# A change to a kernel

A Trainium2 kernel in Tile. Each change is traced through the code before it is run; then its result is given, and at the end why.

## The inputs

From the reference program:

~~~python
D_MODEL = 1024
BATCH = 1
SEQ = 1024
DEPTH = 1
D_RNN = D_MODEL
RNN_BLOCKS = 8
RNN_BLOCK_W = D_RNN // RNN_BLOCKS
CONV_RNN = 4
RG_LRU_C = 8.0
DIFF_HEADS = 4
DIFF_HEAD_DIM = 64
DIFF_QK = DIFF_HEADS * 2 * DIFF_HEAD_DIM
DIFF_WIDTH = DIFF_HEADS * 2 * DIFF_HEAD_DIM
FOX_HEADS = 8
FOX_HEAD_DIM = 64
FOX_WIDTH = FOX_HEADS * FOX_HEAD_DIM
N_BUCKETS = 32
MAX_EXACT = N_BUCKETS // 2
MAX_DISTANCE = 128
Q_BLOCK = 128
D_FF = ((8 * D_MODEL // 3 + 127) // 128) * 128
CONV_FFN = 3
N_BRANCH = 3
EPS = 1e-6
IN_WIDTHS = (D_RNN, D_RNN, DIFF_QK, DIFF_QK, DIFF_WIDTH, FOX_WIDTH, FOX_WIDTH, FOX_WIDTH, FOX_HEADS, N_BRANCH * D_MODEL)
N_IN = int(sum(IN_WIDTHS))
IN_SPLITS = tuple(int(v) for v in np.cumsum(IN_WIDTHS)[:-1])
MIX_WIDTH = 2 * D_MODEL
SSD_WIDTH = MIX_WIDTH // 2
SSD_HEAD_DIM = 64
SSD_HEADS = SSD_WIDTH // SSD_HEAD_DIM
SSD_GROUPS = 2
SSD_HEADS_PER_GROUP = SSD_HEADS // SSD_GROUPS
SSD_STATE = 128
SSD_CONV = 4
SSD_CHUNK = 128
HGRN_WIDTH = MIX_WIDTH // 4
def setup_inputs(seed=0):
    out = dict(first_inputs(seed))
    for name, value in second_inputs(seed + 1).items():
        if name != "x":
            out[name + "_2"] = value
    return out
def setup_inputs(seed=0):
    import zlib
    import numpy as np
    out = dict(_drawn_inputs(seed))
    spreads = {}
    factors = {'rg_b_r': 64.0,
     'rg_b_i': 55.795,
     'diff_lq1': 8.0,
     'diff_subln_g': 4.408,
     'gate_b': 8.0,
     'norm2_g': 4.648,
     'ffn_conv_b': 4.464,
     'ssd_d_2': 2.671}
    for name, (base, spread) in spreads.items():
        noise = np.random.default_rng([zlib.crc32(name.encode()), seed]).standard_normal(out[name].shape)
        drawn = base * np.exp(spread * noise) if base else spread * noise
        out[name] = __import__('jax').numpy.asarray(drawn.astype(out[name].dtype))
    for name, factor in factors.items():
        out[name] = (out[name] * factor).astype(out[name].dtype)
    return out
~~~

## The kernel

This version passes the check below. Parts that the changes do not touch are left out, as marked.

~~~python
import math
from contextlib import ExitStack, contextmanager
from itertools import chain, islice
import numpy as np
import concourse.bass as bass
import concourse.tile as tile
from concourse import mybir
F32 = mybir.dt.float32
F32R = mybir.dt.float32r
I32 = mybir.dt.int32
AF = mybir.ActivationFunctionType
ALU = mybir.AluOpType
AX = mybir.AxisListType
PSUM = bass.MemoryType.PSUM
DRAM = bass.MemoryType.DRAM
P = 128
T = 1024
NT = 8
D = 1024
# ... lines 20 to 31 left out
        return math.trunc(v / q) * q
    a = cut(math.pi / 2, 11)
    b = cut(math.pi / 2 - a, 11)
    return a, b, math.pi / 2 - a - b
def constants():
    i = np.arange(P)
    oh = np.zeros((32, T), np.float32)
    for n in range(T):
        oh[bucket(T - 1 - n), n] = 1.0
    mk = np.zeros((7, P, P), np.int32)
    for lv in range(7):
        b = 64 >> lv
        mk[lv] = (i[:, None] // (2 * b) == i[None, :] // (2 * b)) & (i[:, None] % (2 * b) < b) & (i[None, :] % (2 * b) >= b)
    eye = np.eye(P, dtype=np.float32)
    return {
        "ident": eye,
        "onehot": oh,
        "flip": np.ascontiguousarray(eye[::-1]),
        "cmask": np.where(i[:, None] >= i[None, :], 0.0, 1e30).astype(np.float32),
        "hmask": mk,
        "triu": np.where(i[:, None] <= i[None, :], 0.0, -3e38).astype(np.float32),
    }
class K:
    def __init__(s, tc, I, C, ctx):
        s.tc, s.nc, s.I, s.C, s.ctx = tc, tc.nc, I, C, ctx
        pool = lambda name, bufs, **k: ctx.enter_context(tc.tile_pool(name=name, bufs=bufs, **k))
        s.cst = pool("cst", 1)
        s.small = pool("small", 4)
# ... lines 60 to 84 stand in the diff
        for c in main:
            owed += c * ratio
            while owed > 0:
                got = next(fill, None)
                if got is None:
                    break
                owed -= got
        for _ in fill:
            pass
    def consts(s):
        nc = s.nc
        s.ident = s.cst.tile([P, P], F32, name="ident")
        s.mh = s.cst.tile([P, 1], F32, name="mh")
        nc.gpsimd.memset(s.mh, -0.5)
        s.one = s.cst.tile([P, 1], F32, name="one")
        nc.gpsimd.memset(s.one, 1.0)
    VEC = [
        ("rnn_conv_w", 32), ("rnn_conv_b", 8), ("rg_b_r", 8), ("rg_b_i", 8), ("rg_a", 8),
        ("gate_b", 24), ("diff_subln_g", 1),
        ("ffn_conv_w", 132), ("ffn_conv_b", 44),
        ("ssd_conv_w_2", 48), ("ssd_conv_b_2", 12), ("ssd_norm_w_2", 8), ("hgrn_norm_w_2", 4),
        ("s5_norm_w_2", 4), ("hgrn_lower_bounds_2", 4), ("s5_glu_b_2", 8), ("s5_d_2", 4),
    ]
    def vectors(s, vp):
        nc = s.nc
        rows = sum(r for _, r in s.VEC)
        nb = (rows + P - 1) // P
        s.cv = s.cst.tile([P, nb * P], F32, name="cv")
        s.col = {}
        raw = vp.tile([P, nb, P], F32, name="vraw")
        nc.gpsimd.memset(raw, 0.0)
        at = 0
# ... lines 117 to 128 left out
        for b in range(nb):
            t = s.tt()
# ... lines 131 to 136 left out
        raw = s.wp.tile(shape, F32, name=s.nm("wr"), tag="wr", bufs=s.NW[0])
        s.nc.sync.dma_start(out=raw, in_=src)
        return raw
    def wload(s, src, shape, raw=None):
        raw = raw or s.wraw(src, shape)
        hi = s.wp.tile(shape, F32R, name=s.nm("wh"), tag="wh", bufs=s.NW[1])
        lo = s.wp.tile(shape, F32R, name=s.nm("wl"), tag="wl", bufs=s.NW[2])
        return s.split(raw, hi, lo, s.weng)
    NW = (3, 4, 4)
    def wc(s, src, c0, n=P, raw=None):
        return s.wload(src[:, :, c0 : c0 + n], [P, src.shape[1], n], raw)
# ... lines 148 to 162 left out
        ps = ps[:, half * 512 : half * 512 + 512]
# ... lines 164 to 168 left out
    def proj_c(s, ps, w, H, m=P):
# ... lines 170 to 181 left out
    def proj_cy(s, ps, w, H, m=P):
# ... lines 183 to 186 left out
            for f, h, l in ((slice(0, 512), H[0], H[2]), (slice(512, 1024), H[1], H[3])):
                s.mm(ps[:m, f], a, h[:, k, :], k == 0, False)
                s.mm(ps[:m, f], a, l[:, k, :], False, False)
                s.mm(ps[:m, f], b, h[:, k, :], False, k == nk - 1)
            if k % 2:
                yield 2.6
    def proj_t(s, ps, w, H, t):
        h, l = (H[0], H[2]) if t < 4 else (H[1], H[3])
        c = (t % 4) * P
        for i, (k, whi, wlo) in enumerate(w):
            st, sp = i == 0, i == len(w) - 1
            a, b = h[:, k, c : c + P], l[:, k, c : c + P]
            s.mm(ps, a, whi, st, False)
            s.mm(ps, a, wlo, False, False)
            s.mm(ps, b, whi, False, sp)
    def slot(s, b=False, shape=(P, 8, 512)):
        return (s.hb if b else s.hp).tile(list(shape), F32R, name=s.nm("H"), tag="H")
    def newH(s):
        return [s.slot() for _ in range(4)]
    def rstd(s, ss, n, cols=1):
        nc = s.nc
        v = s.small.tile([P, cols], F32, name=s.nm("var"), tag=f"var{cols}")
        r = s.small.tile([P, cols], F32, name=s.nm("rstd"), tag=f"rstd{cols}")
        nc.gpsimd.tensor_scalar(out=v, in0=ss, scalar1=1.0 / n, scalar2=EPS, op0=ALU.mult, op1=ALU.add)
        for c in range(cols):
            nc.gpsimd.tensor_tensor(out=r[:, c : c + 1], in0=v[:, c : c + 1], in1=s.mh, op=ALU.pow)
        return r
    def to_H(s, xn, H, t, new=None):
# ... lines 215 to 221 stand in the diff
            for k in range(n):
                nc.tensor.transpose(ps[:, k * P : (k + 1) * P], xn[:, (k0 + k) * P : (k0 + k + 1) * P], s.ident)
            ps = ps.rearrange("p (k c) -> p k c", c=P)
            o = hi[:, k0 : k0 + n, c : c + P]
            nc.scalar.activation(o, ps, AF.Copy)
            nc.vector.tensor_tensor(out=lo[:, k0 : k0 + n, c : c + P], in0=ps, in1=o.bitcast(F32), op=ALU.subtract)
    def bcast(s, pool, src, n, name, bufs=1):
        t = pool.tile([P, n], F32, name=s.nm(name), tag=name, bufs=bufs)
        s.nc.sync.dma_start(out=t, in_=src.partition_broadcast(P))
        return t
    def norm(s, xt, G, pool, tag="xn", bufs=2):
        nc = s.nc
        xn = pool.tile([P, D], F32, name=s.nm("xn"), tag=tag, bufs=bufs)
        ss = s.sm("ssq")
        nc.scalar.activation(xn, xt, AF.Square, accum_out=ss)
        r = s.rstd(ss, D)
        nc.vector.scalar_tensor_tensor(out=xn, in0=xt, scalar=r, in1=G, op0=ALU.mult, op1=ALU.mult)
        return xn
    def stage_h1(s, p, bias):
        nc = s.nc
        w_in = s.I["w_in"][0].rearrange("(k p) c -> p k c", p=P)
        H = s.newH()
        G = None
        s.pre = []
        for t in range(NT):
            xt = p.tile([P, D], F32, name=s.nm("x"), tag="x", bufs=4)
            nc.sync.dma_start(out=xt, in_=s.I["x"][0, t * P : (t + 1) * P, :])
            if t == 0:
                nc.sync.dma_start(out=s.ident, in_=s.C["ident"])
                G = s.bcast(p, s.I["norm1_g"][0], D, "g1")
            if t == 4:
                s.pre = [(s.pp(), s.wc(w_in, j * P)) for j in range(2)]
            if t in (4, 5):
                s.proj_h(*s.pre[t - 4], H, 0)
            s.to_H(s.norm(xt, G, p, "xn", 4), H, t, s.tt if t > 4 and t % 2 else s.pp)
            if t in (1, 3):
                next(bias, None)
        for ps, w in s.pre:
            s.proj_h(ps, w, H, 1)
        return H
    def gates(s, p, H, out):
        nc = s.nc
        w_in = s.I["w_in"][0].rearrange("(k p) c -> p k c", p=P)
        gb = s.cst.tile([P, 24], F32, name="gbh")
        nc.vector.tensor_scalar(out=gb, in0=s.cv[:, s.col["gate_b"] : s.col["gate_b"] + 24], scalar1=0.5, scalar2=None, op0=ALU.mult)
        for j in range(24):
            w = s.wc(w_in, 5128 + j * P)
            ps = s.pp()
            yield from s.proj_cy(ps, w, H)
            g = p.tile([P, T], F32, name=s.nm("g"), tag="g", bufs=2)
            nc.scalar.activation(g, ps, AF.Tanh, bias=gb[:, j : j + 1], scale=0.5)
            nc.sync.dma_start(out=out[j], in_=g)
            yield 0.0
    def rnn(s, p, H, out, gates):
        nc = s.nc
        w_in = s.I["w_in"][0].rearrange("(k p) c -> p k c", p=P)
        v = lambda n: p.tile([P, 8], F32, name=n, bufs=1)
        av = s.cv[:, s.col["rg_a"] : s.col["rg_a"] + 8]
        sp = s.softplus(av, -1.0, lambda: p.tile([P, 8], F32, name=s.nm("sp"), tag=s.nm("sp")))
        nsp8, sp8 = v("nsp8"), v("sp8")
        nc.vector.tensor_scalar(out=sp8, in0=sp, scalar1=8.0, scalar2=None, op0=ALU.mult)
        nc.vector.tensor_scalar(out=nsp8, in0=sp, scalar1=-8.0, scalar2=None, op0=ALU.mult)
        gw = []
        for n in ("rg_w_r", "rg_w_i"):
            raw = p.tile([P, 8, P], F32, name=n + "raw", tag="a2", bufs=1)
            nc.sync.dma_start(out=raw, in_=s.I[n][0].rearrange("n c d -> c n d"))
            gw.append(s.split(raw, p.tile([P, 8, P], F32R, name=n + "h", bufs=1), p.tile([P, 8, P], F32R, name=n + "l", bufs=1)))
        big = lambda n, b, dt=F32: p.tile([P, T], dt, name=s.nm(n), tag=n, bufs=b)
        def conv(j):
            if j < 2:
                ps = s.pre[j][0]
            else:
                ps = s.pp()
                s.proj_c(ps, s.wc(w_in, j * P), H)
# ... lines 296 to 302 left out
        def ri(j, x):
            res = []
            for (wh, wl), bias in zip(gw, ("rg_b_r", "rg_b_i")):
                ps = s.pp()
# ... lines 307 to 328 left out
        def gate(j, r, h):
            ps = s.pp()
            s.proj_c(ps, s.wc(w_in, 1024 + j * P), H)
# ... lines 332 to 335 left out
        for g in range(5):
# ... lines 337 to 342 left out
            if g == 0:
                for _ in islice(gates, 5):
                    pass
# ... lines 346 to 374 left out
    def lam_and_bias(s, p, TBd):
# ... lines 376 to 382 left out
        for hf in range(2):
            t = s.tt()
# ... lines 385 to 391 left out
        for h in range(4):
# ... lines 393 to 396 left out
            for hf in range(2):
                t = s.tt()
# ... lines 399 to 414 left out
    def qk(s, p, w, H, scale, tag, res):
        nc = s.nc
        ps = s.pp()
# ... lines 418 to 421 left out
        for c, (r, o) in enumerate((halves, halves[::-1])):
            if l is not None:
                nc.scalar.activation(h[o, c, :], ps[r], AF.Copy, scale=scale)
            nc.scalar.activation(h[r, c, :], ps[r], AF.Copy, scale=scale)
            nc.vector.scalar_tensor_tensor(out=h[o, c, :] if l is None else l[r], in0=ps[r], scalar=scale, in1=h[r, c, :].bitcast(F32), op0=ALU.mult, op1=ALU.subtract)
        res.append((h, l))
    def att_proj(s, p, H, u, R):
        w_in = s.I["w_in"][0].rearrange("(k p) c -> p k c", p=P)
        base, i = (2048, u) if u < 4 else (3584, u - 4)
        res = []
        yield from s.qk(p, s.wc(w_in, base + i * P), H, -0.125, "q", res)
        yield from s.qk(p, s.wc(w_in, base + 512 + i * P), H, 1.0, "k", res)
        q, k = res
        if u % 2 == 0:
            s.V = [p.tile([P, NT, P], F32, name=s.nm("v"), tag="v", bufs=3) for _ in range(2)]
            w = s.wt(w_in, base + 1024 + i * P)
            for t in range(0, NT, 2):
                ps = s.pp()
# ... lines 440 to 455 left out
    def transpose_row(s, pt, w, nk):
        nc = s.nc
        for b0 in range(0, nk // P, 4):
            nb = min(4, nk // P - b0)
            t = s.tt()
            for b in range(nb):
                nc.tensor.transpose(t[:, b * P : b * P + P], w[:, (b0 + b) * P : (b0 + b + 1) * P], s.ident)
            t3 = t.rearrange("p (b c) -> p b c", c=P)
            if b0 == 0:
                nc.scalar.activation(pt[:, b0 : b0 + nb, :], t3[:, :nb, :], AF.Copy)
            else:
                nc.vector.tensor_copy(pt[:, b0 : b0 + nb, :], t3[:, :nb, :])
    def sm(s, n):
        return s.small.tile([P, 1], F32, name=s.nm(n), tag=n)
    def diff_steps(s, p, R, u, tb, nlam, g8, out):
        nc = s.nc
        q, k, v = R[u]
        def first(i, res):
            nk = (i + 1) * P
            E, S = [], []
            for c in range(2):
                ps = s.ss()
# ... lines 478 to 491 left out
        def second(i, e, r0, res):
# ... lines 493 to 495 left out
            o = s.tt()
            for b in range(i + 1):
                nc.tensor.matmul(out=o[:, :P], lhsT=pt[:, b, :], rhs=v[:, b, :], start=b == 0, stop=b == i)
            ob = p.tile([P, P], F32, name=s.nm("ob"), tag="ob", bufs=2)
            ssq = s.sm("ssqo")
            nc.scalar.activation(ob, o[:, :P], AF.Square, scale=r0, accum_out=ssq)
            rs = s.rstd(ssq, P)
            nc.vector.tensor_scalar(out=ob, in0=o[:, :P], scalar1=r0, scalar2=rs, op0=ALU.mult, op1=ALU.mult)
            res += [i, ob]
            yield 0.22 * (i + 1)
        def third(i, ob):
            t = s.tt()
            nc.tensor.transpose(t[:, :P], ob, s.ident)
# ... lines 509 to 528 left out
    def fox_forget(s, p, gp, H, out):
        nc = s.nc
        w_in = s.I["w_in"][0].rearrange("(k p) c -> p k c", p=P)
        ps = s.pp()
        s.proj_c(ps, s.wc(w_in, 5120, 8), H, 8)
# ... lines 534 to 539 left out
        rows = d.rearrange("h (c t) -> (h c) t", t=P)
        nc.sync.dma_start(out=d, in_=z)
        parts = wide()[:64].rearrange("p (n t) -> p n t", t=P)
        at = iter(range(NT))
        take = lambda: parts[:, next(at), :]
        x = take()
        nc.sync.dma_start(out=x, in_=rows)
# ... lines 547 to 553 left out
    def fox_steps(s, p, R, u, mask, csum, out):
# ... lines 555 to 557 left out
        for a in range(2):
            nb = p.tile([P, T], F32, name=s.nm("nb"), tag="nb", bufs=2)
            nc.sync.dma_start(out=nb, in_=csum[(u - 4) * 2 + a].partition_broadcast(P))
            nc.vector.tensor_scalar(out=nb, in0=nb, scalar1=-1.0, scalar2=None, op0=ALU.mult)
            NB.append(nb)
        def first(i, out):
            nk = (i + 1) * P
            res = []
            for a in range(2):
                ps = s.ss()
# ... lines 568 to 580 left out
            out += [i, res]
        def second(i, res, out):
            ob = p.tile([P, P], F32, name=s.nm("ob"), tag="ob", bufs=2)
            pts = []
            for e, _ in res:
                pt = p.tile([P, NT, P], F32, name=s.nm("pt"), tag="pt", bufs=2)
                s.transpose_row(pt, e, (i + 1) * P)
                pts.append(pt)
                yield 0.11 * (i + 1)
            o = s.tt()
            for a, (pt, (_, r0)) in enumerate(zip(pts, res)):
                oa = o[:, a * 64 : a * 64 + 64]
                for b in range(i + 1):
                    nc.tensor.matmul(out=oa, lhsT=pt[:, b, :], rhs=v[:, b, a * 64 : a * 64 + 64], start=b == 0, stop=b == i)
                nc.vector.tensor_scalar(out=ob[:, a * 64 : a * 64 + 64], in0=oa, scalar1=r0, scalar2=None, op0=ALU.mult)
                yield 0.22 * (i + 1)
            out += [i, ob]
        def third(i, ob):
            t = s.tt()
            nc.tensor.transpose(t[:, :P], ob, s.ident)
            yT = p.tile([P, P], F32, name=s.nm("yT"), tag="yT", bufs=2)
            nc.scalar.activation(yT, t[:, :P], AF.Copy)
            nc.sync.dma_start(out=out[:, i * P : i * P + P], in_=yT)
        yield from s.stages(first, second, third)
    def stage_branches(s, YR, YD, YF, G, MR, TBd):
        nc = s.nc
        GATES = (4, 3, 4, 2, 4, 3, 3, 0)
        with ExitStack() as x:
# ... lines 609 to 615 stand in the diff
                    s.vectors(vp)
                    for _ in bias:
                        pass
                gates = s.gates(gp, H, G)
# ... lines 620 to 626 stand in the diff
                g8 = c1.tile([P, 1], F32, name="g8")
                nc.vector.tensor_scalar(out=g8, in0=s.vec("diff_subln_g"), scalar1=1.0 - (0.8 - 0.6 * math.exp(0.0)), scalar2=None, op0=ALU.mult)
                p = x.enter_context(s.tc.tile_pool(name="att", bufs=1))
                s.pend = [None, None]
                R = {}
                for _ in s.att_proj(p, H, 0, R):
                    pass
                for u in range(8):
                    if u < 4:
                        tb = p.tile([P, T], F32, name=s.nm("tb"), tag="nb", bufs=2)
                        nc.sync.dma_start(out=tb, in_=TBd[u])
                        main = s.diff_steps(p, R, u, tb, s.nlam, g8, YD[u])
                    else:
                        main = s.fox_steps(p, R, u, mask, csum, YF[u - 4])
                    if u == 7:
                        main = chain(main, s.behind(), s.behind())
                    def fill():
                        if u == 1:
                            yield s.fox_forget(p, gp, H, csum)
                        if u < 7:
                            yield from s.att_proj(p, H, u + 1, R)
                        yield from islice(gates, 5 * GATES[u])
                        if u == 7:
                            yield from s.merge_rnn(gp, G, YR, YD, MR)
                    n = 10.4 * (GATES[u] + (2 if u < 7 else 8) + (2 if u in (1, 3, 5) else 0) + (1 if u == 1 else 0))
                    s.weave(main, fill(), n / (24.0 if u < 4 else 36.0))
    def merge_rnn(s, p, G, YR, YD, MR):
        nc = s.nc
# ... lines 655 to 662 left out
        for d in range(NT):
            w = s.wc(src, d * P)
            g = big()
            nc.sync.dma_start(out=g, in_=G[d])
            ps = s.pp()
# ... lines 668 to 671 left out
    def load_Y(s, p, Y, bufs):
        y4 = [s.slot(False, (P, 2, 4, 512)) for _ in range(2)]
# ... lines 674 to 680 left out
    def merge(s, p, m, G, MR, Yt, YF, M):
        nc = s.nc
        nk = 4
        for b, wn in enumerate(("w_br_diff", "w_br_fox"), 1):
# ... lines 685 to 689 left out
            for d in range(NT):
                w = s.wc(src, d * P)
                g = p.tile([P, T], F32, name=s.nm("gl"), tag="g", bufs=3)
                nc.sync.dma_start(out=g, in_=G[b * 8 + d])
                if b == 1:
                    nc.sync.dma_start(out=m[:, d, :], in_=MR[d])
                ps = s.pp()
# ... lines 697 to 705 left out
    def wout(s, p, M, x2, H):
# ... lines 707 to 711 left out
        for c in range(2):
            w = s.wt(src, c * 256)
            for t in range(0, NT, 4):
                ps = s.pp().rearrange("p (t c) -> p t c", c=256)
# ... lines 716 to 721 left out
        xn = None
        late = []
        for t in range(NT):
            if t < NT:
                ps = s.pp()
# ... lines 727 to 729 left out
            if t:
                if t % 4 == 1:
                    H[t // 4], H[2 + t // 4] = (s.slot() for _ in range(2))
                if t < NT - 1:
                    s.to_H(xn, H, t - 1)
            if t < NT - 2:
                xn = s.norm(x2[:, t, :], G2, p, "g", 3)
            else:
                late.append(s.norm(x2[:, t, :], G2, s.wp, "wr", s.NW[0]))
# ... lines 739 to 742 left out
    def defer(s, H, late):
        def rest(new):
            for t, xn in enumerate(late, NT - len(late)):
                s.to_H(xn, H, t, new)
        s.rest = rest
    def stage_ffn(s, H, x2, x3, H3out=True):
# ... lines 749 to 752 left out
        with ExitStack() as x:
            p = x.enter_context(s.tc.tile_pool(name="ff", bufs=2))
# ... lines 755 to 757 left out
            def ups(g):
                act = s.slot(True, (P, 2, 2, T))
                for j in range(2):
                    f = 2 * g + j
                    U = []
                    for off in (0, NF):
                        ps = s.pp()
                        if f == off:
                            w = s.wc(up, 0, P, s.raw)
                            s.proj_h(ps, w, H, 0)
                            s.rest(s.ss)
                            s.proj_h(ps, w, H, 1)
                        else:
                            s.proj_c(ps, s.wc(up, (off + f) * P), H)
# ... lines 772 to 782 left out
            def downs(gs, acts):
# ... lines 784 to 787 left out
                rows, late = [], []
                for t in range(NT):
                    ps = s.ss()
                    tk = slice(t * P, t * P + P)
                    for j in range(n1 + 1):
                        if last and t > 1 and j == 2:
                            if t % 4 == 2:
                                H3[t // 4], H3[2 + t // 4] = (s.slot() for _ in range(2))
                            s.to_H(rows[t - 2], H3, t - 2)
# ... lines 797 to 805 left out
                    if last:
                        xf = s.norm(x2[:, t, :], Gf, p, "u", 4)
                        nc.sync.dma_start(out=x3[t], in_=xf)
                        if t < NT - 2:
                            rows.append(s.norm(xf, Gp, p, "u", 4))
                        else:
                            late.append(s.norm(xf, Gp, s.wp, "wr", s.NW[0]))
# ... lines 813 to 836 left out
    def ts(s, out, a, s1, op0, s2=None, op1=None):
        if op1 is None:
# ... lines 839 to 925 left out
    def s5_prep(s, p):
        nc = s.nc
        I = s.I
        new = lambda n, sh, tag=None: p.tile([P] + sh, F32, name="p_" + n, tag="p_" + (tag or n))
# ... lines 930 to 932 left out
        lr, li = new("lr", [16]), new("li", [16])
        for i, o in enumerate((lr, li)):
            t = s.pp()
# ... lines 936 to 938 left out
        step = new("step", [16])
# ... lines 940 to 942 left out
        br, bi = new("br", [16, 16], "W0"), new("bi", [16, 16], "W1")
        for o, n in ((br, "s5_b_re_2"), (bi, "s5_b_im_2")):
            nc.sync.dma_start(out=o, in_=I[n][0].rearrange("(q g) p h -> (g p) q h", g=2))
        cr, nci = new("cr", [16, 16]), new("nci", [16, 16])
        craw = new("craw", [4, 2, 64], "st")
        for o, n, sign in ((cr, "s5_c_re_2", 1.0), (nci, "s5_c_im_2", -1.0)):
# ... lines 949 to 951 left out
            t = s.pp()
# ... lines 953 to 959 left out
        mag, ang = new("mag", [16]), new("ang", [16])
# ... lines 961 to 965 left out
        PR, PI_ = new("PR", [16, 9]), new("PI", [16, 9])
        tm = new("tm", [16, 9])
# ... lines 968 to 978 left out
        f1, f2 = new("f1", [16]), new("f2", [16])
        for i in range(9):
            a, b = (new(n, [16], t) for n, t in zip((f"ph{i}", f"pi{i}"), (("nr", "den"), ("t1", "cor"), (None, None))[min(i, 2)]))
# ... lines 982 to 989 left out
        TB = [[new(f"T{k}{j}", [16, n]) for j in range(2)] for k, n in enumerate((16, 8))]
# ... lines 991 to 998 left out
        nr, den, cor, coi, t1 = (new(n, [16]) for n in ("nr", "den", "cor", "coi", "t1"))
# ... lines 1000 to 1014 left out
        bbr, bbi = new("bbr", [16, 16]), new("bbi", [16, 16])
        tb = new("tb", [16, 16], "tw")
        bq = lambda X: X.unsqueeze(2).to_broadcast([P, 16, 16])
        s.cmul(bbr, bbi, bq(cor), bq(coi), br, bi, tb)
        zero = new("zero", [7 * 16], "tw")
# ... lines 1020 to 1023 left out
        def products(part):
# ... lines 1025 to 1031 left out
            CA = [p.tile([P, 2, 9, 16], F32, name=s.nm("p_CA"), tag=f"p_CA{j}") for j in range(2)]
# ... lines 1033 to 1042 left out
        W, CA = products(0)
        yield 0.3
        for part in range(8):
# ... lines 1046 to 1049 left out
            t = s.pp()
# ... lines 1051 to 1056 left out
            t = s.pp()
# ... lines 1058 to 1063 left out
            TC = [p.tile([P, 2, 8, 16], F32, name=s.nm("p_TC"), tag=f"p_W{j}") for j in range(2)]
# ... lines 1065 to 1074 left out
            if part < 7:
                W, CA = products(part + 1)
            yield 0.3
            yield 0.3
    def s5_core(s, p, H, YH, YL):
        nc = s.nc
        w_in = s.I["w_in_2"][0].rearrange("(k p) c -> p k c", p=P)
# ... lines 1082 to 1084 left out
        def front(i):
            ps = s.pp()
            w = s.wc(w_in, 4624 + i * P, P, s.raw if i == 0 else None)
# ... lines 1088 to 1102 left out
        def core(i, UT):
            G, CA, TC = four("G", [2, 4, P], "GK", 2), four("CA", [2, 4, P], "CA"), four("TC", [2, 4, P], "TC")
            for o, d in ((G, s.s5G), (CA, s.s5CA), (TC, s.s5T)):
                nc.sync.dma_start(out=o, in_=d[i])
            xx = [s.tt(), s.tt()]
            for q in range(4):
                for g2 in range(2):
                    r = slice(g2 * 64, g2 * 64 + 64)
                    for j in range(2):
                        nc.tensor.matmul(out=xx[j][r, q * P : q * P + P], lhsT=G[:, j, q, r], rhs=UT[:, 2 * q + g2, :], start=True, stop=True)
# ... lines 1113 to 1135 left out
        def back(i, UT, KI, CA, S):
            ysb = four("ysb", [8, P], "a", 3)
            for g2 in range(2):
                t = s.tt()
# ... lines 1140 to 1171 left out
    def s5_gate(s, H, gate):
        w_in = s.I["w_in_2"][0].rearrange("(k p) c -> p k c", p=P)
        for c in range(2):
            w = s.wt(w_in, 5136 + c * 256)
            for t in range(0, NT, 2):
                ps = s.tt().rearrange("p (t c) -> p t c", c=256)
# ... lines 1178 to 1181 left out
    def s5_glu(s, p, gate, YH, YL, MIX):
        nc = s.nc
        I = s.I
# ... lines 1185 to 1188 left out
        for t in range(NT):
            ps = s.pp()
# ... lines 1191 to 1202 left out
            ss = s.sm("ssq")
            nc.scalar.activation(v[:, 512:], v[:, :512], AF.Square, accum_out=ss)
            r = s.rstd(ss, 512)
            nc.vector.scalar_tensor_tensor(out=v[:, :512], in0=v[:, :512], scalar=r, in1=W5, op0=ALU.mult, op1=ALU.mult)
            nc.sync.dma_start(out=MIX[t][:, 1536:2048], in_=v[:, :512])
    def stage_hgrn(s, H, MIX):
        nc = s.nc
        I = s.I
        w_in = I["w_in_2"][0].rearrange("(k p) c -> p k c", p=P)
        with ExitStack() as x:
            c1 = x.enter_context(s.tc.tile_pool(name="hgc", bufs=1))
            p = x.enter_context(s.tc.tile_pool(name="hg", bufs=1))
# ... lines 1215 to 1229 left out
            def front(hd):
                ps = s.pp()
                s.proj_c(ps, s.wc(w_in, 2576 + hd * P), H)
# ... lines 1233 to 1235 left out
                ps = s.pp()
                s.proj_c(ps, s.wc(w_in, 3088 + hd * P), H)
# ... lines 1238 to 1246 left out
            def values(hp):
                out = []
                for c0, func in ((3600, AF.Copy), (4112, AF.Silu)):
                    w = s.wt(w_in, c0 + hp * 256)
                    dst = p.tile([P, NT, 256], F32, name=s.nm("vg"), tag=f"vg{c0}", bufs=s.nvg)
                    for t in range(NT):
                        ps = s.pp()
# ... lines 1254 to 1259 left out
            def levels(hd):
# ... lines 1261 to 1263 left out
                for c in range(0, NT, 4):
                    t = s.tt()
# ... lines 1266 to 1270 left out
                for lv in range(7):
# ... lines 1272 to 1281 left out
                    for c in range(0, NT, 4):
                        t = s.tt()
# ... lines 1284 to 1288 left out
            def across(hd):
                q, k, cum, A = QK.pop(hd)
# ... lines 1291 to 1301 left out
                for c in range(0, NT, 4):
                    t = s.tt()
# ... lines 1304 to 1307 left out
                ob = p.tile([P, NT, P], F32, name=s.nm("ob"), tag="ob")
                S = None
                for c in range(NT):
                    vc = V[:, c, :]
                    o = s.tt()
# ... lines 1313 to 1315 left out
                    if c < NT - 1:
                        st = s.tt()
# ... lines 1318 to 1324 left out
                    ss = s.sm("ssq")
                    nc.scalar.activation(ob[:, c, :], o[:, :P], AF.Square, accum_out=ss)
                    r = s.rstd(ss, P)
                    nc.vector.scalar_tensor_tensor(out=ob[:, c, :], in0=o[:, :P], scalar=r, in1=GS[:, c, :], op0=ALU.mult, op1=ALU.mult)
                    yield 0.8
                nc.sync.dma_start(out=MIX[:, :, 1024 + hd * P : 1024 + hd * P + P].rearrange("t p d -> p t d"), in_=ob)
            s.nvg = 1
            for _ in front(0):
                pass
            z = s.ssd_z(p, H, s.z_d)
            for _ in islice(z, 6):
                pass
            s.weave(levels(0), values(0), 42.0 / 16)
            s.weave(across(0), front(1), 21.0 / 7)
            s.weave(levels(1), chain(front(2), s.ssd_dt(p, H, s.CL, s.CD, s.ac_d)), 31.0 / 16)
            s.weave(across(1), islice(z, 6), 15.0 / 7)
            s.weave(levels(2), values(1), 42.0 / 16)
            s.weave(across(2), front(3), 21.0 / 7)
            s.weave(levels(3), islice(z, 8), 21.0 / 16)
            s.weave(across(3), z, 12.0 / 7)
    def ssd_z(s, p, H, z_d):
        w_in = s.I["w_in_2"][0].rearrange("(k p) c -> p k c", p=P)
        for c in range(4):
            w = s.wt(w_in, c * 256)
            for t in range(NT):
                ps = s.pp()
# ... lines 1351 to 1353 left out
                s.nc.sync.dma_start(out=z_d[t][:, c * 256 : c * 256 + 256], in_=zt)
                yield 2.6
    def ssd_xbc(s, p, H, xs_d, bc_d, bt_d):
        nc = s.nc
        w_in = s.I["w_in_2"][0].rearrange("(k p) c -> p k c", p=P)
        for j in range(12):
            ps = s.pp()
            w = s.wc(w_in, 1024 + j * P)
# ... lines 1362 to 1369 left out
            if j >= 8:
                nc.sync.dma_start(out=bc_d[:, :, j - 8, :].rearrange("c p t -> p c t"), in_=xc.rearrange("p (c t) -> p c t", t=P))
            if j < 10:
                xt = p.tile([P, NT, P], F32, name=s.nm("sxt"), tag="sxt", bufs=2)
                for c in range(0, NT, 4):
                    t = s.tt()
                    for q in range(4):
                        nc.tensor.transpose(t[:, q * P : q * P + P], xc[:, (c + q) * P : (c + q + 1) * P], s.ident)
                    nc.scalar.activation(xt[:, c : c + 4, :], t.rearrange("p (a b) -> p a b", b=P), AF.Copy)
                o = xs_d[:, :, j * P : j * P + P] if j < 8 else bt_d[:, :, (j - 8) * P : (j - 7) * P]
                nc.sync.dma_start(out=o.rearrange("t p d -> p t d"), in_=xt)
            yield 11.0
    def ssd_dt(s, p, H, CL, CD, ac_d):
        nc = s.nc
        w_in = s.I["w_in_2"][0].rearrange("(k p) c -> p k c", p=P)
        new = lambda n, sh: p.tile(sh, F32, name="dt_" + n)
        ps = s.pp()
        s.proj_c(ps, s.wc(w_in, 2560, 16), H, 16)
        z16 = new("z16", [16, T])
# ... lines 1389 to 1391 left out
        z = new("z", [P, P])
        nc.sync.dma_start(out=z, in_=zd)
        col = new("col", [16, 2])
        nc.sync.dma_start(out=col[:, 0:1], in_=s.I["ssd_dt_bias_2"].rearrange("o h -> h o"))
        nc.sync.dma_start(out=col[:, 1:2], in_=s.I["ssd_a_log_2"].rearrange("o h -> h o"))
        rep = new("rep", [16, 16, NT])
        nc.vector.tensor_copy(rep, s.ident[:16, :16].unsqueeze(2).to_broadcast([16, 16, NT]))
        t = s.tt()
        nc.tensor.matmul(out=t[:, :2], lhsT=rep.rearrange("p h c -> p (h c)"), rhs=col, start=True, stop=True)
        ba = new("ba", [P, 2])
        nc.vector.tensor_copy(ba, t[:, :2])
        a = new("a", [P, 1])
# ... lines 1404 to 1406 left out
        dt = s.softplus(z, 1.0, lambda: new(s.nm("sp"), [P, P]))
        ac, de, ea = new("ac", [P, P]), new("de", [P, P]), new("ea", [P, P])
        s.ts(de, dt, a, ALU.mult)
        nc.vector.tensor_tensor_scan(ac, s.one.to_broadcast([P, P]), de, 0.0, ALU.mult, ALU.add)
        nc.sync.dma_start(out=ac_d, in_=ac)
# ... lines 1412 to 1414 left out
        t = s.tt()
        for i, X in enumerate((dt, ac, de, ea)):
            nc.tensor.transpose(t[:, i * P : i * P + P], X, s.ident)
        nc.vector.tensor_copy(CL.rearrange("p i c -> p (i c)"), t)
        nc.vector.tensor_copy(z, ea[:, P - 1 : P].to_broadcast([P, P]))
        t = s.tt()
        nc.tensor.matmul(out=t[:, :P], lhsT=z, rhs=s.ident, start=True, stop=True)
        nc.vector.tensor_copy(CD, t[:, :P])
        yield 8.0
    def ssd_chunks(s, p, CL, CD, ac_d, xs_d, z_d, bc_d, bt_d, MIX):
        nc = s.nc
        I = s.I
        big = lambda n, b: p.tile([P, 1024], F32, name=s.nm(n), tag=n, bufs=b)
        hc = lambda X: X.rearrange("p (h c) -> p h c", c=NT)
        col = lambda i, c, n: hc(CL[:, i, :])[:, :, c].unsqueeze(2).to_broadcast([P, 16, n])
        h3 = lambda X, n: X.rearrange("p (h n) -> p h n", n=n)
        cs = {}
        def load(c):
            BC = p.tile([P, 4, P], F32, name=s.nm("sBC"), tag="sBC", bufs=2)
            nc.sync.dma_start(out=BC, in_=bc_d[c])
            M = p.tile([P, 16, P], F32, name=s.nm("sM"), tag="sM", bufs=2)
            nc.sync.dma_start(out=M, in_=ac_d.rearrange("(h c) t -> c h t", c=NT)[c].partition_broadcast(P))
            xs, zt = big("sxs", 2), big("szt", 2)
            nc.sync.dma_start(out=xs, in_=xs_d[c])
            Bt = p.tile([P, 256], F32, name=s.nm("sBt"), tag="sBt", bufs=2)
            nc.sync.dma_start(out=Bt, in_=bt_d[c])
            nc.sync.dma_start(out=zt, in_=z_d[c])
            return M, BC, xs, Bt, zt
        def bc(BC):
            t = s.tt()
# ... lines 1445 to 1449 left out
        def prep(c, SC, M, BC, xs, Bt, zt):
            for h in range(16):
                nc.vector.scalar_tensor_tensor(out=M[:, h, :], in0=M[:, h, :], scalar=hc(CL[:, 1, :])[:, h, c : c + 1], in1=tri, op0=ALU.add, op1=ALU.min)
# ... lines 1453 to 1463 left out
        d16 = s.bcast(p, I["ssd_d_2"][0], 16, "sd")
# ... lines 1465 to 1469 left out
        for c in range(NT):
# ... lines 1471 to 1473 left out
            yd = s.ss()
# ... lines 1475 to 1481 left out
            if c:
                yo = s.ss()
# ... lines 1484 to 1492 left out
            if c < NT - 1:
                st = s.ss()
# ... lines 1495 to 1499 left out
                else:
                    nc.gpsimd.tensor_tensor(out=h3(H2, 64), in0=h3(Hs, 64), in1=hc(CD)[:, :, c].unsqueeze(2).to_broadcast([P, 16, 64]), op=ALU.mult)
# ... lines 1502 to 1505 left out
            ss = s.small.tile([P, 2], F32, name=s.nm("ssq2"), tag="ssq2")
            for g in range(2):
                nc.scalar.activation(zt[:, g * 512 : g * 512 + 512], y[:, g * 512 : g * 512 + 512], AF.Square, accum_out=ss[:, g : g + 1])
            r = s.rstd(ss, 512, 2)
# ... lines 1510 to 1512 left out
            nc.sync.dma_start(out=MIX[c][:, 0:1024], in_=y)
            s.ssd_done = c + 1
            yield 0.0
    def mix_rows(s, p, MIX, k0, ts, Mx):
        for t in ts:
            assert k0 or t < s.ssd_done
            row = p.tile([P, D], F32, name=s.nm("mrow"), tag="mrow", bufs=2)
            s.nc.sync.dma_start(out=row, in_=MIX[t][:, k0 * P : k0 * P + D])
            if t % 4 == 0:
                Mx[t // 4], Mx[2 + t // 4] = (s.slot() for _ in range(2))
            s.to_H(row, Mx, t)
            yield 0.9
    def out_part(s, p, MIX, acc_d, Mx2):
        src = s.I["w_out_2"][0].rearrange("(k p) c -> p k c", p=P)
        Mx = [None] * 4
        for c in range(4):
            w = s.wt(src[:, 8:16, :], c * 256)
            for t in range(0, NT, 2):
                if c == 0:
                    yield from s.mix_rows(p, MIX, 8, (t, t + 1), Mx)
                if c == 3 and t >= 4:
                    yield from s.mix_rows(p, MIX, 0, (t - 4, t - 3), Mx2)
                ps = s.tt().rearrange("p (t c) -> p t c", c=256)
                for q in range(2):
                    s.proj_t(ps[:, q, :], w, Mx, t + q)
                o = p.tile([P, 2, 256], F32, name=s.nm("ao"), tag="ao", bufs=2)
                s.nc.scalar.activation(o, ps, AF.Copy)
                s.nc.sync.dma_start(out=acc_d[t : t + 2, :, c * 256 : c * 256 + 256].rearrange("t p c -> p t c"), in_=o)
                yield 5.2
        yield from s.mix_rows(p, MIX, 0, range(4, 7), Mx2)
    def stage_out(s, p, MIX, acc_d, x3, out, Mx):
        nc = s.nc
        src = s.I["w_out_2"][0].rearrange("(k p) c -> p k c", p=P)
        acc = p.tile([P, NT, D], F32, name="oacc", bufs=1)
        def first(c, w, ts):
            for t in ts:
                ps = s.tt().rearrange("p (t c) -> p t c", c=256)
                for q in range(2):
                    s.proj_t(ps[:, q, :], w, Mx, t + q)
                o = acc[:, t : t + 2, c * 256 : c * 256 + 256]
                s.add(o, ps, o)
        w = [s.wt(src[:, 0:8, :], c * 256) for c in (0, 1)]
        for t in range(NT):
            nc.sync.dma_start(out=acc[:, t, :], in_=acc_d[t])
        Gp = s.bcast(p, s.I["post_norm_w_2"][0], D, "gpost")
        for ts in ((0, 2), (4,), (6,)):
            for c in range(2):
                first(c, w[c], ts)
            if ts[0] == 0:
                for _ in s.mix_rows(p, MIX, 0, (7,), Mx):
                    pass
        w = [s.wt(src[:, 0:8, :], c * 256) for c in (2, 3)]
        for t in range(NT):
            xt = p.tile([P, D], F32, name=s.nm("x3"), tag="x3", bufs=2)
            nc.sync.dma_start(out=xt, in_=x3[t])
            ps = s.tt()
            for c in range(2):
                s.proj_t(ps[:, c * 256 : c * 256 + 256], w[c], Mx, t)
            s.add(acc[:, t, 512:], ps, acc[:, t, 512:])
            y = p.tile([P, D], F32, name=s.nm("oy"), tag="oy", bufs=2)
            ss = s.sm("ssq")
            nc.scalar.activation(y, acc[:, t, :], AF.Square, accum_out=ss)
            r = s.rstd(ss, D)
            nc.vector.scalar_tensor_tensor(out=y, in0=acc[:, t, :], scalar=r, in1=Gp, op0=ALU.mult, op1=ALU.mult)
            s.add(y, y, xt)
            nc.sync.dma_start(out=out[t], in_=y)
    def block1(s, X3):
        YR = s.scratch("yr_d", [8, P, T])
        YD = s.scratch("yd_d", [4, P, T])
        YF = s.scratch("yf_d", [4, P, T])
        G = s.scratch("g_d", [24, P, T])
        MR = s.scratch("mr_d", [8, P, T])
        TBd = s.scratch("tb_d", [4, P, T])
        pool = lambda n, b=1: s.tc.tile_pool(name=n, bufs=b)
        s.stage_branches(YR, YD, YF, G, MR, TBd)
# ... lines 1588 to 1600 stand in the diff
        xs_d = s.scratch("xs_d", [NT, P, 1024])
        s.z_d = s.scratch("z_d", [NT, P, 1024])
        bc_d = s.scratch("bc_d", [NT, P, 4, P])
        bt_d = s.scratch("bt_d", [NT, P, 256])
# ... lines 1605 to 1611 stand in the diff
                    with pool("s5") as p:
                        core = s.s5_core(p, H, YH, YL)
                        with pool("sx") as px:
                            xbc = s.ssd_xbc(px, H, xs_d, bc_d, bt_d)
                            next(core)
                            s.rest(s.tt)
                            s.weave(islice(core, 13), xbc, 132.0 / 142)
                        pg = late.enter_context(s.tc.tile_pool(name="s5gt", bufs=1, side="right"))
                        gate = pg.tile([P, NT, 512], F32, name="s5gate")
                        s.weave(core, s.s5_gate(H, gate), 42.0 / 40)
                    with pool("s5g") as p:
                        s.s5_glu(p, gate, YH, YL, MIX)
# ... lines 1624 to 1639 stand in the diff
        s.s5_scratch()
        H = s.block1(X3)
        s.block2(H, X3, out)
NAMES = """x norm1_g w_in rnn_conv_w rnn_conv_b rg_w_r rg_b_r rg_w_i rg_b_i rg_a diff_lq1 diff_lk1 diff_lq2 diff_lk2
diff_subln_g rel_bias fox_b_f gate_b w_br_rnn w_br_diff w_br_fox w_out norm2_g ffn_up ffn_conv_w ffn_conv_b ffn_down
final_g pre_norm_w_2 post_norm_w_2 w_in_2 w_out_2 ssd_conv_w_2 ssd_conv_b_2 ssd_dt_bias_2 ssd_a_log_2 ssd_d_2
ssd_norm_w_2 hgrn_lower_bounds_2 hgrn_norm_w_2 s5_lambda_re_2 s5_lambda_im_2 s5_log_step_2 s5_b_re_2 s5_b_im_2
s5_c_re_2 s5_c_im_2 s5_d_2 s5_glu_w_2 s5_glu_b_2 s5_norm_w_2""".split()
def kernel(**inputs):
    import concourse.bacc as bacc
    from concourse.bass_utils import run_bass_kernel_spmd
    nc = bacc.Bacc("TRN2", target_bir_lowering=False, num_devices=1)
    arrays, I, C = {}, {}, {}
    for group, src in ((I, {n: inputs[n] for n in NAMES}), (C, constants())):
        for name, a in src.items():
            a = np.ascontiguousarray(a)
            full = ("in_" if group is I else "const_") + name
            arrays[full] = a
            group[name] = nc.dram_tensor(full, a.shape, mybir.dt.from_np(a.dtype), kind="ExternalInput").ap()
    out = nc.dram_tensor("out_0_dram", (1, T, D), F32, kind="ExternalOutput").ap()
    with tile.TileContext(nc) as tc:
        with ExitStack() as ctx:
            K(tc, I, C, ctx).run(out[0].rearrange("(t p) d -> t p d", p=P))
    r = run_bass_kernel_spmd(nc, [arrays], core_ids=[0])
    return r.results[0]["out_0_dram"]
~~~

## The check

Each version is built for the chip and then run in the instruction-level simulator with its race detector on. The run must end, and the outputs must be finite and agree with the reference within bounds. A version can fail by a data race, a semaphore race, a deadlock, NaN or inf, wrong values, a read of memory that it has not written, or a refusal by the build. The simulator fills memory that was never written with NaN and refuses most reads of bytes that still belong to an earlier tile. Tile gives a tile its slot at its first write; tiles of one tag take their slots in the order in which the code first writes them, while other ready work may be reordered; a deadlock over slots is found when the kernel is built.

## Change 1, to the kernel above

~~~diff
--- before.py
+++ after.py
@@ -60,25 +60,37 @@
         s.wp = pool("wp", 4)
         s.hp = pool("hp", 4)
         s.dram = pool("dram", 1, space=DRAM)
-        s.n = 0
-        s.weng = None
+        s.lower = pool("lower", 1, space=PSUM)
+        s.n = s.npp = 0
+        s.weng = s.single = None
+        s.rows = s.pp
     def nm(s, base):
         s.n += 1
         return f"{base}_{s.n}"
     def scratch(s, name, shape):
         return s.dram.tile(shape, F32, name=name, tag=name)
     @contextmanager
-    def banks(s, pp, ss, tt):
-        assert 2 * pp + 2 * ss + tt <= 8
-        s.nb = {"pp": pp, "ss": ss, "tt": tt}
-        with s.tc.tile_pool(name=s.nm("psum"), bufs=1, space=PSUM) as s.psum:
+    def banks(s, ss, tt):
+        assert 2 * ss + tt <= 4
+        with s.tc.tile_pool(name=s.nm("psum"), bufs=1, space=PSUM) as s.upper:
+            s.nss, s.ntt, s.lend = ss, tt, 0
             yield
+    def pair(s, pool, tag, n):
+        return pool.tile([P, 1024], F32, name=s.nm(tag), tag=tag, bufs=n)
     def pp(s):
-        return s.psum.tile([P, 1024], F32, name=s.nm("pp"), tag="pp", bufs=s.nb["pp"])
+        s.npp += 1
+        return s.pair(s.lower, "pp", 2) if s.npp % (2 + s.lend) < 2 else s.ss()
     def ss(s):
-        return s.psum.tile([P, 1024], F32, name=s.nm("ss"), tag="ss", bufs=s.nb["ss"])
+        return s.pair(s.upper, "ss", s.nss) if s.nss else s.pair(s.lower, "pp", 2)
     def tt(s):
-        return s.psum.tile([P, 512], F32, name=s.nm("tt"), tag="tt", bufs=s.nb["tt"])
+        if s.single is not None:
+            if not s.single:
+                ps = [s.pp(), s.pp()]
+                s.single = [None] * 4 + [p[:, h * 512 : h * 512 + 512] for p in ps for h in range(2)]
+            t = s.single.pop(0)
+            if t is not None:
+                return t
+        return s.upper.tile([P, 512], F32, name=s.nm("tt"), tag="tt", bufs=s.ntt)
     @staticmethod
     def weave(main, fill, ratio):
         owed = 0.0
@@ -215,7 +227,7 @@
         nc = s.nc
         hi, lo = (H[0], H[2]) if t < 4 else (H[1], H[3])
         c = (t % 4) * P
-        new = new or (s.pp if s.nb["pp"] else s.tt)
+        new = new or s.rows
         n = 4 if new == s.tt else 8
         for k0 in range(0, 8, n):
             ps = new()
@@ -609,7 +621,8 @@
             gp = x.enter_context(s.tc.tile_pool(name="gt", bufs=2))
             csum = s.scratch("csum", [8, T])
             pool = lambda n, b=1: s.tc.tile_pool(name=n, bufs=b)
-            with s.banks(3, 0, 2):
+            with s.banks(1, 2):
+                s.lend = 1
                 with pool("h1", 2) as p, pool("vecs") as vp, pool("lamb") as lp:
                     bias = s.lam_and_bias(lp, TBd)
                     H = s.stage_h1(p, bias)
@@ -620,7 +633,7 @@
                 with pool("rnn") as p:
                     for _ in s.rnn(p, H, YR, gates):
                         pass
-            with s.banks(2, 1, 2):
+                s.lend = 0
                 c1 = x.enter_context(s.tc.tile_pool(name="attc", bufs=1))
                 mask = c1.tile([P, P], F32, name="cmask")
                 nc.sync.dma_start(out=mask, in_=s.C["cmask"])
@@ -1588,13 +1601,14 @@
         with ExitStack() as x:
             s.hb = x.enter_context(pool("hb", 2))
             acc = x.enter_context(pool("x2p", 1)).tile([P, NT, T], F32, name="acc")
-            with s.banks(4, 0, 0):
+            with s.banks(2, 0):
+                s.lend = 2
                 M, H = [None] * 4, [None] * 4
                 with pool("s5p", 1) as sp, pool("mg", 1) as p:
                     s.weng = s.nc.gpsimd
                     s.weave(chain(s.merge(p, acc, G, MR, s.Yd, YF, M), s.wout(p, M, acc, H)), s.s5_prep(sp), 11 / 125.0)
-            s.weng = None
-            with s.banks(2, 2, 0):
+                s.weng = None
+                s.lend = 0
                 return s.stage_ffn(H, acc, X3)
     def block2(s, H, X3, out):
         MIX = s.scratch("mix_d", [NT, P, 2 * D])
@@ -1605,7 +1619,7 @@
         s.ac_d = s.scratch("ac_d", [P, P])
         acc_d = s.scratch("acc_d", [NT, P, D])
         pool = lambda n: s.tc.tile_pool(name=n, bufs=1)
-        with s.banks(2, 0, 4):
+        with s.banks(0, 4):
             with pool("s5y") as yp:
                 YH, YL = (yp.tile([P, 4, T], F32R, name=n) for n in ("s5yh", "s5yl"))
                 with ExitStack() as late:
@@ -1624,16 +1638,18 @@
             c1 = s.ctx.enter_context(pool("sdc"))
             s.CL, s.CD = c1.tile([P, 4, P], F32, name="sCL"), c1.tile([P, P], F32, name="sCD")
             s.stage_hgrn(H, MIX)
-        Mx = [None] * 4
-        with s.banks(0, 2, 4), pool("ob") as po:
-            with pool("sd") as p:
-                ssd = s.ssd_chunks(p, s.CL, s.CD, s.ac_d, xs_d, s.z_d, bc_d, bt_d, MIX)
-                fill = s.out_part(po, MIX, acc_d, Mx)
-                for _ in islice(fill, 6):
-                    pass
-                s.weave(ssd, fill, 84.0 / 59)
-        with s.banks(0, 0, 8), pool("ot") as p:
-            s.stage_out(p, MIX, acc_d, X3, out, Mx)
+            Mx = [None] * 4
+            s.rows = s.tt
+            with pool("ob") as po:
+                with pool("sd") as p:
+                    ssd = s.ssd_chunks(p, s.CL, s.CD, s.ac_d, xs_d, s.z_d, bc_d, bt_d, MIX)
+                    fill = s.out_part(po, MIX, acc_d, Mx)
+                    for _ in islice(fill, 6):
+                        pass
+                    s.weave(ssd, fill, 84.0 / 59)
+            s.single = []
+            with pool("ot") as p:
+                s.stage_out(p, MIX, acc_d, X3, out, Mx)
     def run(s, out):
         X3 = s.scratch("x3_d", [NT, P, D])
         s.consts()
~~~

### Trace

1. The diff, hunk by hunk.
- `__init__`: a persistent PSUM pool `lower`, a counter `npp`, `single`, and `rows = s.pp`. `banks` now takes only `(ss, tt)` and opens `upper`. `pp()` picks `lower` tag "pp" (2 pairs) or `ss()` by `npp % (2 + lend)`. `ss()` falls back to `lower` when `nss` is 0. `tt()` can cut pairs into halves.
- `to_H`: the default for `new` becomes `s.rows`.
- `stage_branches`: `banks(3, 0, 2)` and then `banks(2, 1, 2)` become one `banks(1, 2)`, with `lend` 1 and then 0.
- `block1`: `banks(4, 0, 0)` and then `banks(2, 2, 0)` become one `banks(2, 0)`, with `lend` 2 and then 0.
- `block2`: `banks(0, 4)` covers everything. `rows = s.tt` is set before the ssd part, and `single = []` before `stage_out`.

2. PSUM space. A [P, 1024] F32 pair is 4096 bytes per partition, which is two 2 KiB banks. `lower` has 2 pairs, so 4 banks. `upper` is 2*1+2 = 4 in branches, 2*2 = 4 in block1 and 4 in block2. Each total is 8 banks of 8, as in the Trainium skill's PSUM page. The space fits exactly.

3. Names. `lend`, `nss` and `ntt` are set in `banks` before its `yield`, and every printed `pp()` call runs inside a `banks` block. `s.nb` was read only in `to_H`, `pp`, `ss` and `tt`, all of which are rewritten. The test `new == s.tt` compares bound methods of the same object, so it holds for a stored `s.tt` too. Nothing is undefined.

4. The pair rotation under `lend = 1`. Before the change, three pairs stood in one tag, so a new tile could take any free one. Now a call with `npp % 3 == 2` can use only the single "ss" buffer, and the calls with residue 0 or 1 can use only the two `lower` buffers. Question: does any tile stay live across a call that maps to its own buffer?

5. `stage_h1` holds two tiles for a long time: `s.pre = [(s.pp(), s.wc(w_in, j * P)) for j in range(2)]` at t == 4. They get half 0 by `s.proj_h(*s.pre[t - 4], H, 0)` at t = 4 and 5. They get half 1 only after the loop, by `s.proj_h(ps, w, H, 1)`, and are taken up again in `rnn` by `ps = s.pre[j][0]`. Counting the calls from `npp = 0`:
- t=0: `to_H(..., s.pp)` has n = 8, so one call. npp=1, residue 1, lower.
- t=1: npp=2, residue 2, ss. Then `next(bias)` runs.
- t=2: npp=3, residue 0, lower.
- t=3: npp=4, residue 1, lower. Then `next(bias)` runs.
- t=4: pre[0] has npp=5, residue 2, ss. pre[1] has npp=6, residue 0, lower. `to_H` has npp=7, residue 1, lower.
- t=5: `t > 4 and t % 2` selects `s.tt`, so there is no pair call. pre[1] is first written here.
- t=6: `to_H` through `s.pp` has npp=8, residue 2, ss.
- t=7: `s.tt` again.

6. Does the bias generator shift the count? The printed takings in `lam_and_bias` are both `t = s.tt()`, and `single` is None then, so `npp` is untouched. Lines 376 to 382, 385 to 391, 393 to 396 and 399 to 414 are left out. No printed line there takes a pair. `vectors` uses `s.tt()` and comes after `stage_h1`. `consts` takes no PSUM. On the printed lines the count stands.

7. Can the t=6 tile get its buffer? "ss" has `s.nss` = 1 buffer. pre[0] took it at its first write, the half 0 matmul at t=4, which precedes the t=6 transposes in code order. It becomes free only after its last accessor. Those accessors include the half 1 matmuls after the loop and `conv(0)` in `rnn`.

8. Could the half 1 matmuls run before t=6's `to_H`? Half 1 is columns 512 to 1023, taken from H[1] and H[3]. For t >= 4, `to_H` has `hi, lo = (H[1], H[3])`, and t=6 writes columns 256 to 383 of them, through the PSUM tile that waits. The matmuls therefore need the Copy and subtract of t=6. Those need the transposes of t=6, the transposes need the ss buffer, and that buffer needs pre[0] finished. The cycle is closed. Reordering other ready work does not break it, because each edge is a data dependency or a slot release. The inner lines of `proj_h` (164 to 168) are left out, but the later read in `conv(0)` belongs to the same tile and needs the whole projection anyway.

9. Cross-check against the old code. With three buffers in one tag, pre[0] and pre[1] hold two, and t=4 and then t=6 share the third. That works. The new rotation sends call n+4 to the residue of call n+1, so with n = 4 the free lower buffer left by t=4 is never offered to t=6. A start of n divisible by 3 would avoid the clash, but four calls precede pre.

10. Remaining places, briefly. In `block1`, `npp % 4 < 2` alternates two lower calls with two ss calls, and the printed users finish each pair soon. `stage_ffn` with `lend = 0` has 2 lower and 2 ss pairs, the same numbers as before. In `block2`, `nss` 0 sends `ss()` to the two lower pairs, which matches the former 2 for ssd. `stage_out` uses four upper singles and then four halves of two lower pairs. Each half is 512 wide, one bank, so `start` flags in neighbouring halves do not clear each other. No earlier fault shows in these places, and all come after the first stage.

11. Forecast. The t=6 `to_H` in `stage_h1` should wait for the single "ss" buffer held by pre[0], whose release waits for t=6's own rows of H. This holds on every schedule and is a slot deadlock that should be found when the kernel is built. The only doubt is an unseen pair call inside `lam_and_bias`.

Verdict before the run: it deadlocks (chance of passing: 5 in 100).

### Result

The version deadlocked.

~~~text
DeadlockException: Deadlock detected!
Tile ss_75_369 (needed by I-370, InstMatmult from kernel.py::235) is waiting for a slot of tag 'ss' of pool 'psum_1' (bufs=1); all of that tag's slots are held by ss_50_254.
Tile wh_126_724 (needed by I-726, InstActivation from kernel.py::167) is waiting for a slot of tag 'wh' of pool 'wp' (bufs=4); all of that tag's slots are held by wh_105_563, wh_119_660, wh_52_257, wh_56_264.
Tile wr_152_958 (needed by I-959, InstDMACopy from kernel.py::150) is waiting for a slot of tag 'wr' of pool 'wp' (bufs=3); all of that tag's slots are held by wr_125_722, wr_136_804, wr_140_862.
If the tiles on a line above must be live at the same time, raise bufs= for their tag or give some of them another tag.
  line 1676, in kernel: with tile.TileContext(nc) as tc:
~~~

## Trying a fix

Steps 5, 7 and 8 found this fault: ss_50_254 is pre[0], call 5, holding the only 'ss' buffer; ss_75_369 is the t=6 tile, call 8, whose transpose waits at line 235. The wh and wr lines name weight tiles queued up behind it.

~~~diff
--- before.py
+++ after.py
@@ -266,5 +266,5 @@
             if t in (4, 5):
                 s.proj_h(*s.pre[t - 4], H, 0)
-            s.to_H(s.norm(xt, G, p, "xn", 4), H, t, s.tt if t > 4 and t % 2 else s.pp)
+            s.to_H(s.norm(xt, G, p, "xn", 4), H, t, s.tt if t > 4 else s.pp)
             if t in (1, 3):
                 next(bias, None)
~~~

Rows 5, 6 and 7 now go through the two `tt` banks, so no pair is requested after the t=4 row until both `pre` tiles have their second half. The PSUM total stays at 8 banks. The count leaves `stage_h1` at 7, so the next pair call takes 'ss', likely after `conv(0)` has freed it. That order, the rotation in `block1` and the never written pairs of the last `tt` refill remain risks. Chance of passing: 80 in 100.

The patched version passed the check.

The run confirms that the slot cycle is gone and that no later stage hid a second fault for the check; the patched version was not run on a chip. The patch cures the fault. It gives up the pair for row 6, whose two halves now share the `tt` banks with rows 5 and 7. That `conv(0)` frees 'ss' first rested on left-out lines.

## Why change 1 failed

The rule is Tile's slot rule, stated in the check and in the message: a tile waits for a slot of its own tag until a holder is released, and a free slot of another tag does not help. The old code kept three pairs under one tag, so the row at t=6 could reuse the pair of t=4 while both `pre` tiles stayed live.

On a chip. The build stops while the instructions are being ordered, so no program exists and nothing reaches a chip.

The trace in hindsight. Steps 5, 7 and 8 decided it and hold: the recount gives the same calls and the same columns for t=6. Step 6 rested on left-out lines of `lam_and_bias`; the clash in 'ss' fits its count, so that doubt is likely settled. Step 8 also noted that the inside of `proj_h` was left out. Step 10 named no second fault, though its "the printed users finish each pair soon" rested partly on left-out bodies. The failing build did not test those later stages, but the patched version, which keeps their bank layout and lowers the call count by one from t=6 on, passed.

To carry over. When one shared PSUM tag is split into pools chosen by a call counter, number the calls around every tile that stays live across other calls. Then check that no later call which its completion depends on maps to a tag whose slots are all held by tiles that cannot be released before that call. Sharing a tag is harmless while one slot can come free: the t=4 row shares the two `lower` slots with pre[1]. An equal total of banks does not show this.
